# A change to a kernel

A Trainium2 kernel in Tile. Each change is traced through the code before it is run; then its result is given, and at the end why.

## The inputs

From the reference program:

~~~python
D_MODEL = 1024
BATCH = 1
SEQ = 256
DEPTH = 2
N_META = 16
BLOCK = 128
PAD = BLOCK - N_META
ROPE_THETA = 10000.0
NORM_EPS = 1e-6
MASK_VALUE = -1e30
MLA_HEADS = 8
MLA_Q_LORA = 256
MLA_KV_LORA = 128
MLA_NOPE = 64
MLA_ROPE = 32
MLA_V = 64
MLA_QK = MLA_NOPE + MLA_ROPE
SB_HEADS = 8
SB_HEAD_DIM = 64
DIFF_HEADS = 4
DIFF_HEAD_DIM = 64
DIFF_V_DIM = 2 * DIFF_HEAD_DIM
N_BRANCHES = 3
MLA_OUT = MLA_HEADS * MLA_V
SB_OUT = SB_HEADS * SB_HEAD_DIM
DIFF_QK = DIFF_HEADS * 2 * DIFF_HEAD_DIM
DIFF_OUT = DIFF_HEADS * DIFF_V_DIM
BRANCH_WIDTH = MLA_OUT + SB_OUT + DIFF_OUT
D_FF = 4 * D_MODEL
IN_SIZES = (MLA_Q_LORA, MLA_KV_LORA, MLA_ROPE,
            SB_OUT, SB_OUT, SB_OUT,
            DIFF_QK, DIFF_QK, DIFF_OUT,
            N_BRANCHES * D_MODEL)
IN_COLS = sum(IN_SIZES)
GRID_W = 64
CTX_LEN = 256
N_MIXERS = 4
MIX_RET, MIX_NAT, MIX_POOL, MIX_SWA = 0, 1, 2, 3
N_RET = len(range(MIX_RET, DEPTH, N_MIXERS))
N_NAT = len(range(MIX_NAT, DEPTH, N_MIXERS))
def setup_inputs(seed=0):
    out = dict(first_inputs(seed))
    for name, value in second_inputs(seed + 1).items():
        if name != "x":
            out[name + "_2"] = value
    return out
def setup_inputs(seed=0):
    import zlib
    import numpy as np
    out = dict(_drawn_inputs(seed))
    spreads = {}
    factors = {'ln1_g': 2.728,
     'mla_cq_norm_g': 8.0,
     'mla_ckv_norm_g': 8.0,
     'mla_q_norm_g': 8.0,
     'mla_k_norm_g': 8.0,
     'diff_q_norm_g': 5.307,
     'diff_k_norm_g': 5.942,
     'diff_lambda': 3.595,
     'diff_out_norm_g': 5.27,
     'gate_b': 8.0,
     'b_mod_2': 8.0,
     'norm_g_2': 8.0,
     'ret_gn_g_2': 8.0,
     'nat_rpb_2': 64.0,
     'final_norm_g_2': 8.575}
    for name, (base, spread) in spreads.items():
        noise = np.random.default_rng([zlib.crc32(name.encode()), seed]).standard_normal(out[name].shape)
        drawn = base * np.exp(spread * noise) if base else spread * noise
        out[name] = jnp.asarray(drawn.astype(out[name].dtype))
    for name, factor in factors.items():
        out[name] = (out[name] * factor).astype(out[name].dtype)
    return out
~~~

## The kernel

This version passes the check below. Parts that the changes do not touch are left out, as marked.

~~~python
import math
from contextlib import ExitStack
import numpy as np
import concourse.bass as bass
import concourse.tile as tile
from concourse import mybir
F32 = mybir.dt.float32
F32R = mybir.dt.float32r
BF16 = mybir.dt.bfloat16
AF = mybir.ActivationFunctionType
ALU = mybir.AluOpType
AX = mybir.AxisListType
PSUM = bass.MemoryType.PSUM
P = 128
D = 1024
KC = D // P
T = 256
G0, G1, G2, G3 = 32, 80, 48, 48
NM = 16
NT = NM + T
DEPTH = 2
F1 = 4096
F2 = 2816
THIRDS = ((0, 8), (8, 15), (15, 22))
NEG = -1e30
EPS = 1e-6
RAW = 4
ACT_SET = "natural_log_exp_and_others"
def blocks(w, n):
    k, m = w.shape
    return np.ascontiguousarray(
        w.reshape(k // P, P, m // n, n).transpose(2, 1, 0, 3)
    ).reshape(m // n, P, (k // P) * n)
def wide(w):
    return np.ascontiguousarray(np.stack([blocks(w[:512], 256), blocks(w[512:], 256)], axis=1))
def quarters(w):
    return np.ascontiguousarray(np.stack([blocks(w[256 * i:256 * i + 256], 512) for i in range(4)], axis=1))
def cols(v):
    return np.ascontiguousarray(v.reshape(-1, P).T)
def rep(v):
    return np.ascontiguousarray(np.broadcast_to(v.reshape(1, -1), (P, v.size)))
def zpad(w, axis):
    shape = list(w.shape)
    shape[axis] = 1
    return np.concatenate([w, np.zeros(shape, w.dtype)], axis=axis)
def feat(x):
    return np.ascontiguousarray(x.T.reshape(KC, P, -1).transpose(1, 0, 2))
P64 = np.concatenate([np.arange(0, 16), np.arange(32, 48), np.arange(16, 32), np.arange(48, 64)])
SWAP16 = [(i + 16) % 32 for i in range(32)]
def constants_1():
    f = np.float32
    idx = np.arange(P)
    out = {}
    out["ident"] = np.eye(P)
    out["ones64"] = (idx[:, None] // 64 == idx[None, :] // 64) * 1.0
    out["tri"] = (idx[:, None] > idx[None, :]) * -1.0
    out["nones"] = -np.ones((P, P))
    pos = np.arange(NT).astype(f)
    def angles(d):
        half = d // 2
        inv = np.exp(f(-math.log(10000.0)) * (f(2.0) * np.arange(half, dtype=f) / f(d)), dtype=f)
        return (inv[:, None] * pos[None, :]).astype(np.float64)
    a = angles(32)
    out["cosm"] = np.concatenate([np.ones((64, NT)), np.cos(a), np.cos(a), np.zeros((32, NT))])
    out["sinm"] = np.concatenate([np.zeros((64, NT)), -np.sin(a), np.sin(a), np.zeros((32, NT))])
    a = angles(64)
    c, d = np.cos(a), np.sin(a)
    out["cosd"] = np.tile(np.concatenate([c[:16], c[:16], c[16:], c[16:]]), (2, 1))
    out["sind"] = np.tile(np.concatenate([-d[:16], d[:16], -d[16:], d[16:]]), (2, 1))
    q = idx[:, None]
    s1 = np.where(np.arange(NT)[None, :] <= 144 + q, 0.0, NEG)
    s0 = np.where(np.arange(144)[None, :] <= 16 + q, 0.0, NEG)
    sm = np.where(np.arange(16)[None, :] <= q, 0.0, NEG)
    out["masks"] = np.concatenate([s1, s0, sm], axis=1)
    k = idx[:, None]
    b0 = np.where(k < np.arange(NT)[None, :], 0.0, NEG)
    b1 = np.where(128 + k < np.arange(128, NT)[None, :], 0.0, NEG)
    b2 = np.where(256 + k < np.arange(256, NT)[None, :], 0.0, NEG)
    out["maskb"] = np.concatenate([b0, b1, b2], axis=1)
    return out
def constants_2():
    f = np.float32
    out = {}
    i = np.arange(T)[None, :]
    for kt in range(2):
        j = kt * P + np.arange(P)[:, None]
        out[f"diff{kt}"] = i - j
    inv = f(10000.0) ** (-np.arange(0, 256, 2, dtype=f) / f(256))
    a = (inv[:, None] * np.arange(T).astype(f)[None, :]).astype(np.float64)
# ... lines 90 to 94 left out
def pack(items):
    off, parts, n = {}, [], 0
    for name, a in items:
        a = np.asarray(a, np.float32)
        off[name] = (n, n + a.shape[1])
        n += a.shape[1]
        parts.append(a)
    return np.ascontiguousarray(np.concatenate(parts, axis=1)), off
def nat_bias(rpb):
    h = rpb.shape[0]
    src = np.concatenate([rpb.reshape(h, 15 * 31), np.full((h, 1), NEG, rpb.dtype)], axis=1)
    q = np.arange(T)
    r, c = q[:, None] // 64, q[:, None] % 64
    a, cc = q[None, :] // 64, q[None, :] % 64
    start = np.clip(c - 8, 0, 48)
    inside = (cc >= start) & (cc < start + 16)
    idx = np.where(inside, (a - r + 7) * 31 + np.clip(cc - c + 15, 0, 30), 15 * 31)
    b = np.take(src, idx.reshape(-1), axis=1).reshape(h, 2, P, T)
    return np.ascontiguousarray(b.transpose(0, 2, 1, 3)).reshape(h, P, 2 * T)
def layout(inp):
    g = {k: np.asarray(v) for k, v in inp.items()}
    arr, off = {}, {}
    arr["x1"] = feat(np.concatenate([g["meta_tokens"], g["x"][0]], axis=0))
    arr["ctx"] = feat(g["ctx_2"][0])
    dfp = (np.arange(16)[:, None] * 64 + P64[None, :]).reshape(-1)
    cidx = np.concatenate([
# ... lines 121 to 132 left out
        uk = np.take(u, kidx, axis=1).reshape(P, 4, 256).transpose(1, 0, 2)
        wmla.append(np.concatenate([uq, uk], axis=2))
        wuv.append(np.take(u, vidx, axis=1))
        wbr.append(np.concatenate([blocks(g["w_branch"][l][b * 512:(b + 1) * 512], 256) for b in range(3)], axis=0))
        wout.append(blocks(g["w_out"][l], P))
        wf1.append(blocks(g["w_ff1"][l], P))
        wf2.append(np.stack([blocks(g["w_ff2"][l][b * 1024:(b + 1) * 1024], P) for b in range(4)]))
    for name, w in (("win", win), ("wmla", wmla), ("wuv", wuv), ("wbr", wbr), ("wout", wout),
                    ("wf1", wf1), ("wf2", wf2)):
        arr[name] = np.ascontiguousarray(np.stack(w))
    arr["wmod"] = np.ascontiguousarray(g["w_mod_2"].transpose(0, 2, 1)).reshape(DEPTH, 72, P, D)
    arr["cvec"] = np.ascontiguousarray(np.stack([g["c_2"][0], g["c_ctx_2"]]))
    fidx = np.concatenate([
        np.concatenate([np.arange(f * P, f * P + P), F2 + np.arange(f * P, f * P + P)]) for f in range(F2 // P)])
    arr["fin"] = np.stack([
        blocks(np.take(g["ffn_w_in_2"][l, s], fidx, axis=1), P) for l in range(DEPTH) for s in range(2)])
    for n, (lo, hi) in enumerate(THIRDS):
        arr[f"fout{n}"] = np.stack([
            blocks(g["ffn_w_out_2"][l, s][lo * P:hi * P], P) for l in range(DEPTH) for s in range(2)])
    ridx = np.concatenate([
        np.concatenate([np.arange(h * 256, h * 256 + 256), 1024 + np.arange(h * 256, h * 256 + 256),
                        2048 + np.arange(h * 512, h * 512 + 512), 4096 + np.arange(h * 512, h * 512 + 512)])
        for h in range(4)])
    w = np.take(g["ret_w_in_2"][0], ridx, axis=1)
    arr["rin"] = blocks(
        np.concatenate([w.reshape(D, 4, 1536)[:, :, :512], w.reshape(D, 4, 1536)[:, :, 1024:]], axis=2)
        .reshape(D, 4096), P)
    arr["rinv"] = quarters(w.reshape(D, 4, 1536)[:, :, 512:1024].reshape(D, 2048))
    arr["rout"] = np.stack([blocks(g["ret_w_out_2"][0][b * 512:(b + 1) * 512], 256) for b in range(4)])
    arr["nqkv"] = blocks(g["nat_w_qkv_2"][0][:, :2 * D], P)
    arr["nv"] = wide(g["nat_w_qkv_2"][0][:, 2 * D:])
    arr["nwo"] = blocks(g["nat_w_o_2"][0], P)
    arr["nbias"] = nat_bias(g["nat_rpb_2"][0])
    con1 = constants_1()
    arr["con0"], off["con0"] = pack([(n, con1.pop(n)) for n in ("ident", "masks", "maskb")])
    arr["con1"], off["con1"] = pack(con1.items())
    arr["con2"], off["con2"] = pack(constants_2().items())
    v = []
    for l in range(DEPTH):
        v.append((f"ln1{l}", cols(g["ln1_g"][l])))
        v.append((f"ln2{l}", cols(g["ln2_g"][l])))
        v.append((f"cq{l}", cols(g["mla_cq_norm_g"][l])))
        v.append((f"ckv{l}", cols(g["mla_ckv_norm_g"][l])))
        for nm, key in (("mq", "mla_q_norm_g"), ("mk", "mla_k_norm_g")):
            v.append((f"{nm}{l}", np.concatenate([g[key][l], np.zeros(32, np.float32)])[:, None]))
        v.append((f"dq{l}", np.tile(g["diff_q_norm_g"][l][P64], 2)[:, None]))
        v.append((f"dk{l}", np.tile(g["diff_k_norm_g"][l][P64], 2)[:, None]))
        v.append((f"do{l}", g["diff_out_norm_g"][l][:, None]))
        v.append((f"gb{l}", cols(g["gate_b"][l])))
        v.append((f"bm{l}", cols(g["b_mod_2"][l])))
        v.append((f"ng{l}", np.concatenate([cols(g["norm_g_2"][l, j]) for j in range(3)], axis=1)))
    v.append(("gn", cols(g["ret_gn_g_2"][0])))
    v.append(("fg", cols(g["final_norm_g_2"])))
    v.append(("dec", np.concatenate([rep(g["ret_decay_f_2"][0]), rep(g["ret_decay_b_2"][0])], axis=1)))
    arr["vec"], off["vec"] = pack(v)
    arr["lam"] = g["diff_lambda"].reshape(DEPTH, 256)
    return arr, off
def body(tc, a, off, outs, stop=None):
    nc = tc.nc
    act, dve, pool, pe = nc.scalar, nc.vector, nc.gpsimd, nc.tensor
    uid = [0]
    def tl(pl, shape, tag, dt=F32, bufs=None):
        uid[0] += 1
        kw = {} if bufs is None else {"bufs": bufs}
        return pl.tile(shape, dt, tag=tag, name=f"{tag}_{uid[0]}", **kw)
    def mk(name, bufs=1, **k):
        return tc.tile_pool(name=name, bufs=bufs, **k)
# ... lines 200 to 208 left out
    W = NT
    act.preload_act_table_set(ACT_SET)
    def acc(shape):
        return tl(ps, shape, "acc", bufs=3)
    def att(shape):
        return tl(ps, shape, "att", bufs=3)
    def nrm(shape):
        return tl(ps, shape, "nr", bufs=2)
    vec = tl(cpool, [P, a["vec"].shape[1]], "vec")
    nc.scalar.dma_start(vec, a["vec"])
    x = [tl(xpool, [P, NT], f"x{k}") for k in range(KC)]
    def V(name, i=None):
        lo, hi = off["vec"][name]
        return vec[:, lo:hi] if i is None else vec[:, lo + i:lo + i + 1]
# ... lines 223 to 226 left out
    onesr = tl(cpool, [P, P], "onesr", F32R)
    act.activation(onesr, ones, AF.Copy)
    ident = tl(cpool, [P, P], "ident")
    identb = tl(cpool, [P, P], "identb", BF16)
# ... lines 231 to 237 left out
    def constants():
        nc.sync.dma_start(con1, a["con1"])
        for dst, name in ((ones64r, "ones64"), (trir, "tri"), (nonesr, "nones")):
            act.activation(dst, c1[name], AF.Copy)
        con0 = tl(wpool, [P, 1024], "raw", bufs=RAW)
        nc.sync.dma_start(con0[:, :a["con0"].shape[1]], a["con0"])
        for name, dst in (("ident", ident), ("ident", identb), ("masks", masks), ("maskb", maskb)):
            lo, hi = off["con0"][name]
            dve.tensor_copy(dst, con0[:, lo:hi])
    mod = [(tl(cpool, [P, 2, 72], f"mod{l}"), tl(cpool, [P, 2, 24], f"amod{l}"), tl(cpool, [P, 2, 24], f"gmod{l}"))
           for l in range(DEPTH)]
    def shift(l, v, j, k):
        return mod[l][0][:, v, j * 24 + k:j * 24 + k + 1]
    def A(l, v, j, k):
        return mod[l][1][:, v, j * 8 + k:j * 8 + k + 1]
    def G(l, v, j, k):
        return mod[l][2][:, v, j * 8 + k:j * 8 + k + 1]
    def silu_part(i):
        if i == 0:
            nc.sync.dma_start(cs, a["cvec"].partition_broadcast(P))
        c = cs[:, i // 2, (i % 2) * 512:(i % 2) * 512 + 512]
        t = tl(wpool, [P, 1024], "raw", bufs=RAW)[:, :512]
        sigmoid(t, c)
        dve.tensor_tensor(c, c, t, ALU.mult)
# ... lines 262 to 298 left out
    def step():
        if todo:
            f, *args = todo.pop(0)
            f(*args)
    def pace(every):
        done[:] = [0, every]
    def finish(l, j):
        while len(todo) > (DEPTH - l) * 72 - 24 * (j + 1):
            step()
    gap = []
    def load_w(src):
        done[0] += 1
        if done[1] and done[0] % done[1] == 0:
            step()
        n = src.shape[-1]
        raw = tl(wpool, [P, 1024], "raw", bufs=RAW)
        nc.sync.dma_start(raw[:, :n], src)
        if not gap:
            gap.append(tl(wpool, [P, 48], "gap"))
        hi = tl(wpool, [P, 1024], "whi", F32R, bufs=4)
        lo = tl(wpool, [P, 1024], "wlo", F32R, bufs=4)
        act.activation(hi[:, :n], raw[:, :n], AF.Copy)
        dve.tensor_tensor(lo[:, :n], raw[:, :n], hi[:, :n].bitcast(F32), ALU.subtract)
        return hi, lo
    def cut(pair, c):
        return pair[0][:, c], pair[1][:, c]
    def mm3(out, w, x, start, stop):
        pe.matmul(out, w[0], x[0], start=start, stop=False)
        pe.matmul(out, w[1], x[0], start=False, stop=False)
        pe.matmul(out, w[0], x[1], start=False, stop=stop)
    def mmw(out, w, xs, base=0, stride=P, first=True, last=True):
        m = len(xs)
        for k, x_ in enumerate(xs):
            o = base + k * stride
            mm3(out, cut(w, slice(o, o + P)), x_, first and k == 0, last and k == m - 1)
    def lead(ws, xs, parts):
        N = max(c.stop for c in parts)
        ps_ = [acc([P, N]) for _ in ws]
        for c in parts:
            for k, x_ in enumerate(xs):
                for p, w in zip(ps_, ws):
                    mm3(p[:, c], cut(w, slice(k * P, k * P + P)), cut(x_, c), k == 0, k == KC - 1)
        return ps_
    queue, late = [], []
    def fill():
        d = late[:]
        late.clear()
        if queue:
            queue.pop(0)()
        for f in d:
            f()
    def put(f, *args):
        queue.append(lambda: f(*args))
    def weave(gens, lag):
        gens, live, n = list(gens), [], 0
        while gens or live:
            if gens and n % lag == 0:
                live.append(gens.pop(0))
            live = [g for g in live if next(g, live) is not live]
            fill()
            n += 1
        while queue or late:
            fill()
    def split(src, hi, lo):
        act.activation(hi, src, AF.Copy)
        dve.tensor_tensor(lo, src, hi.bitcast(F32), ALU.subtract)
    def rstd(ss, n, N):
        t = tl(small, [P, W if N > T else T], "rln", bufs=2)
        act.activation(t[:, :N], ss, AF.Ln, bias=eps, scale=1.0 / n)
        r = tl(small, [P, W if N > T else T], "rstd", bufs=2)
        act.activation(r[:, :N], t[:, :N], AF.Exp, scale=-0.5)
        return r[:, :N]
    def sigmoid(dst, src, **k):
        act.activation(dst, src, AF.Exp, scale=-1.0, **k)
        act.activation(dst, dst, AF.Ln, bias=1.0)
        act.activation(dst, dst, AF.Exp, scale=-1.0)
    class Sq:
        def __init__(self, parts):
            self.parts, self.N, self.acc, self.last, self.r = parts, parts[-1].stop, None, {}, {}
        def add(self, *xs, eng=pool):
            N = self.N
# ... lines 380 to 390 left out
        def end(self, i, *xs):
            for x_ in xs:
                n = x_.shape[-1]
                s = tl(small, [P, min(W, NT)], "sqp", bufs=4 if W > NT else 1)
                act.activation(s[:, :n], x_, AF.Square)
                if x_ is xs[-1]:
                    self.last[i] = s[:, :n]
                else:
                    c = self.acc[:, self.parts[i]]
                    dve.tensor_tensor(c, c, s[:, :n], ALU.add)
        def rstd(self, i):
            if i not in self.r:
                self.close(i)
            return self.r[i]
        def close(self, i):
            c = self.parts[i]
            n = c.stop - c.start
            p = nrm([P, n])
            pe.matmul(p, ones, self.acc[:, c], start=True, stop=False)
            pe.matmul(p, ones, self.last[i], start=False, stop=True)
            self.r[i] = rstd(p, D, n)
    def htiles():
        return [(tl(hp, [P, W], f"hh{k}", F32R), tl(hp, [P, W], f"hl{k}", F32R)) for k in range(KC)]
    HW = 320
    class Grown:
        def __init__(self, g, c0, N, o=0):
            self.g, self.c0, self.N, self.o = g, c0, N, o
            self.sq, self.h = Sq([slice(0, N)]), []
        def add(self, k):
            d = x[k][:, self.c0:self.c0 + self.N]
            t = [tl(hp, [P, HW], f"{n}{k}", F32R)[:, self.o:self.o + self.N] for n in ("hl", "hh")][::-1]
            act.activation(t[0], d, AF.Copy, scale=V(self.g, k))
            dve.scalar_tensor_tensor(t[1], d, V(self.g, k), t[0].bitcast(F32), ALU.mult, ALU.subtract)
            self.h.append(tuple(t))
        def square(self, k, eng=pool):
            d = x[k][:, self.c0:self.c0 + self.N]
            if k < KC - 1:
                self.sq.add(d, eng=eng)
            else:
                self.sq.end(0, d)
        def rstd(self, pl):
            r = tl(pl, [P, self.N], "rnorm")
            dve.tensor_copy(r, self.sq.rstd(0))
            return r
    first = []
    def dense(src, xs):
        p = acc([P, xs[0][0].shape[-1]])
        mmw(p, first.pop(0) if first else load_w(src), xs)
        return p
    def block1_layer(l, grown):
        q0 = 0 if l == 0 else NM
        Q = NT - q0
# ... lines 443 to 456 left out
        def sq_of(p, N):
            s = tl(small, [P, W], "sq", bufs=2)
            act.activation(s[:, :N], p, AF.Square)
            return s[:, :N]
        def sq2_of(p, N):
            s = sq_of(p, N)
            t = [tl(small, [P, W], n, F32R, bufs=2)[:, :N] for n in ("sqh", "sql")]
            split(s, *t)
            return t
        def ssum(om, parts, N):
            p = nrm([P, N])
            parts = [t for s in parts for t in s]
            for i, s in enumerate(parts):
                pe.matmul(p, om, s, start=i == 0, stop=i == len(parts) - 1)
            return p
        def scaled(p, t, r):
            dve.tensor_tensor(t, p, r, ALU.mult)
            return t
# ... lines 475 to 493 left out
        def rope(p, N, g, cos, sin, dst):
            c0 = NT - N
            act.activation(dst, p, AF.Copy, scale=g)
            t = tl(small, [P, W], "t2", bufs=2)
            dve.stream_shuffle(t[:, :N], dst, SWAP16)
            pool.tensor_tensor(t[:, :N], t[:, :N], sin[:, c0:], ALU.mult)
            dve.tensor_tensor(dst, dst, cos[:, c0:], ALU.mult)
            pool.tensor_tensor(dst, dst, t[:, :N], ALU.add)
        toks = ((0, NM), (NM, P), (NM + P, P))
        def vtiles():
            return tl(ap, [NM, 512], "vm", bufs=2), tl(ap, [P, 2, 512], "vl", bufs=2)
# ... lines 505 to 508 left out
        SW = 432 if l == 0 else 416
        def qscale(s, om, m, n, scale):
            p = nrm([P, ns, m])
            for i, (c, _, t0) in enumerate(segs):
                pe.matmul(p[:, i], s[:, t0 - q0:t0 - q0 + P], om, start=True, stop=True)
            r = tl(mini, [P, 3, 2], "qs", bufs=10)
            act.activation(r[:, :ns, :m], p, AF.Ln, bias=eps, scale=1.0 / n)
            act.activation(r[:, :ns, :m], r[:, :ns, :m], AF.Exp, scale=-0.5)
            dve.tensor_scalar(r[:, :ns, :m], r[:, :ns, :m], scale, None, op0=ALU.mult)
            return r
        def scores(q, k, rows):
            S = att([P, SW])
            pe.matmul(S, identb, masks[:, :SW], start=True, stop=False)
            for i, (c, n, t0) in enumerate(segs):
                pe.matmul(S[:, c:c + n], q[rows, t0 - q0:t0 - q0 + P], k[rows, 0:n], start=False, stop=i == ns - 1)
            return S
# ... lines 525 to 537 left out
        def transposed(e):
            A_ = att([P, 384])
# ... lines 540 to 542 left out
            B = att([NM, Q])
# ... lines 544 to 552 left out
        def attend(heads, v):
            o = NM - q0
            for out, c, n, (As, Bs) in heads:
                pe.matmul(out, v[0][:, c:c + n], Bs[:, :Q], start=True, stop=False)
            for out, c, n, (As, Bs) in heads:
                pe.matmul(out[:, o:Q], v[1][:, 0, c:c + n], As[:, 0:256], start=False, stop=False)
            for out, c, n, (As, Bs) in heads:
                pe.matmul(out[:, o + P:Q], v[1][:, 1, c:c + n], As[:, 256:384], start=False, stop=True)
        outs_ = {}
        def out_tile(n):
            outs_[n] = (tl(ap, [P, Q], "oh", F32R, bufs=6), tl(ap, [P, Q], "ol", F32R, bufs=6))
            return outs_[n]
        full = slice(0, P)
        va, vb = vtiles(), vtiles()
        def mla_values():
            w = load_w(a["wuv"][l])
            for i, (t0, n) in enumerate(toks):
                p = acc([n, 512])
                mm3(p, cut(ckvn, slice(t0, t0 + n)), cut(w, slice(0, 512)), True, True)
                if i == 0:
                    dve.tensor_copy(va[0], p)
                else:
                    act.activation(va[1][:, i - 1], p, AF.Copy)
        def mla_pair(b):
# ... lines 577 to 618 left out
            O = att([P, Q])
            attend([(O[64 * hh:64 * hh + 64], *heads[hh]) for hh in range(2)], va)
            split(O, *out_tile(b))
        def values(n, i, vt, toks):
            p = dense(a["win"][l, n + i], ha)
            f = tl(small, [P, W], "vf", bufs=2)
            scaled(p, f[:, :NT], ra)
            def turn():
                tp = acc([P, 3 * P])
                for ti, (t0, n) in enumerate(toks):
                    pe.transpose(tp[:n, ti * P:ti * P + P], f[:, t0:t0 + n], ident)
                c = i * P
                m, o = (0, 1) if toks[0][1] == NM else (2, 0)
                dve.tensor_copy(vt[1][:, :, c:c + P],
                                tp[:, o * P:(o + 2) * P].rearrange("p (t f) -> p t f", t=2))
                dve.tensor_copy(vt[0][:, c:c + P], tp[:NM, m * P:m * P + P])
            late.append(turn)
        sbq, sbk = {}, {}
        def sb_q(i):
            p = dense(a["win"][l, 4 + i], hq)
            sbq[i] = tl(ap, [P, Q], f"sbq{i}")
            dve.scalar_tensor_tensor(sbq[i], p, 0.125, rq, ALU.mult, ALU.mult)
        def sb_k(i):
            p = dense(a["win"][l, 8 + i], ha)
            sbk[i] = tl(ap, [P, NT], f"sbk{i}")
            scaled(p, sbk[i], ra)
        gates = {}
        def gate(br, i):
            p = dense(a["win"][l, 28 + 8 * br + i], hq)
            gt = tl(ap, [P, Q], "gate1" if br else "gate0", bufs=8)
            sigmoid(gt, scaled(p, gt, rq), bias=ngb[:, 8 * br + i:8 * br + i + 1])
            gates[br, i] = gt
        held = {}
        def branch(br, j):
            if j % 2 == 0:
                held[br] = load_w(a["wbr"][l, 4 * br + j // 2])
            p = acc([P, Q])
            mmw(p, held[br], [outs_[4 * br + i] for i in range(4)], (j % 2) * P, 256)
            g = gates[br, j]
            dve.tensor_tensor(g, p, g, ALU.mult)
            if br:
                pool.tensor_tensor(gates[0, j], gates[0, j], g, ALU.add)
        dfq, dfk = {}, {}
        on64 = c1["ones64"].rearrange("p (m f) -> p m f", m=2)[:, :, 0]
        def df_q(i):
            p = scaled(dense(a["win"][l, 16 + i], hq), tl(small, [P, W], "vf", bufs=2)[:, :Q], rq)
            s = sq_of(p, Q)
            t = tl(ap, [P, Q], "mq", bufs=4)
            rope(p, Q, V(f"dq{l}"), c1["cosd"], c1["sind"], t)
            def stats():
                dfq[i] = (t, qscale(s, on64, 2, 64, 0.125))
            late.append(stats)
        def df_k(i):
            p = scaled(dense(a["win"][l, 20 + i], ha), tl(small, [P, W], "vf", bufs=2)[:, :NT], ra)
            s = sq2_of(p, NT)
            t = tl(ap, [P, NT], "mk", bufs=4)
            rope(p, NT, V(f"dk{l}"), c1["cosd"], c1["sind"], t)
            def stats():
                rs = rstd(ssum(ones64r, [s], NT), 64, NT)
                dve.tensor_tensor(t, t, rs, ALU.mult)
                dfk[i] = t
            late.append(stats)
        ktl = ((2 * P, 416, NM), (P, NT, NT - P), (0, 0, NT))
        def sb_pair(h2):
            ls, ys = [], []
            for hh in range(2):
                rows = slice(64 * hh, 64 * hh + 64)
                Z = att([P, 432])
# ... lines 687 to 692 left out
                L = tl(ap, [P, 432], "e", bufs=4)
# ... lines 694 to 697 left out
                Y = tl(ap, [P, 432], "e", bufs=4)
# ... lines 699 to 704 left out
            for L, Y in zip(ls, ys):
                S = nrm([P, 432])
# ... lines 707 to 715 left out
            O = att([P, Q])
# ... lines 717 to 737 left out
        def df_head(hd):
            S = [scores(dfq[hd][0], dfk[hd], slice(64 * i, 64 * i + 64)) for i in range(2)]
# ... lines 740 to 749 left out
            O = att([P, Q])
# ... lines 751 to 775 left out
        for i in range(8):
            put(branch, 0, i)
        for i in range(4):
            put(df_q, i)
            put(df_k, i)
            put(values, 24, i, vd, toks)
        for i in range(8):
            put(gate, 1, i)
        weave([sb_pair(h) for h in range(4)], 4)
        for i in range(8):
            put(branch, 1, i)
        for i in range(8):
            put(gate, 2, i)
        weave([df_head(h) for h in range(4)], 2)
        for i in range(8):
            branch(2, i)
        mq = []
        for j in range(KC):
            lo = tl(ap, [P, Q], "mq", F32R, bufs=4) if j % 2 else tl(ap, [P, NT], "mk", F32R, bufs=4)[:, :Q]
            mq.append((tl(ap, [P, Q], "gate1", F32R, bufs=8), lo))
            split(gates[0, j], *mq[j])
        def close(k, p, c0, dst, grown):
            dve.tensor_tensor(x[k][:, dst:dst + Q], x[k][:, c0:c0 + Q], p, ALU.add)
            if grown:
                grown.add(k)
                grown.square(k)
        grown = Grown(f"ln2{l}", q0, Q)
        for j in range(KC):
            close(j, dense(a["wout"][l, j], mq), q0, q0, grown)
        ea.close()
        ef = ExitStack()
        fp = ef.enter_context(mk(f"ff{l}"))
        r = grown.rstd(fp)
        tl(fp, [P, G0 if Q > T else G1], "gap")
        us = []
        for i in range(32):
            p = dense(a["wf1"][l, i], grown.h)
            u = tl(fp, [P, Q], "relu", bufs=2)
            dve.scalar_tensor_tensor(u, p, 0.0, r, ALU.max, ALU.mult)
            act.activation(u, u, AF.Square)
            us.append([tl(fp, [P, HW if Q > T else T], f"{n}{i}", F32R)[:, :Q] for n in ("uh", "ul")])
            split(u, *us[i])
        grown = Grown(f"ln1{l + 1}", 0, NT, HW - NT) if l == 0 else None
        for j in range(KC):
            p = acc([P, Q])
            for b in range(4):
                mmw(p, load_w(a["wf2"][l, b, j]), us[8 * b:8 * b + 8], first=b == 0, last=b == 3)
            close(j, p, q0, 0, grown)
        ef.close()
        return grown
    pace(7)
    first.append(load_w(a["win"][0, 0]))
    for k in range(KC):
        nc.sync.dma_start(x[k], a["x1"][:, k])
    first += [load_w(a["win"][0, i]) for i in (1, 2)]
    grown = Grown("ln10", 0, NT)
    for k in range(KC):
        grown.add(k)
    for k in range(KC):
        grown.square(k, dve)
    for l in range(DEPTH):
        grown = block1_layer(l, grown)
    es1.close()
    if stop == 1:
        for k in range(KC):
            nc.sync.dma_start(outs[0][:, k], x[k][:, 0:T])
        es.close()
        return
    es2 = ExitStack()
    W = 512
    small = es2.enter_context(mk("small2", 2))
    xcp = es2.enter_context(mk("xres2"))
    hp = es2.enter_context(mk("hp2"))
    tl(xcp, [P, 80], "gap")
    xc = [tl(xcp, [P, T], f"xc{k}") for k in range(KC)]
    for k in range(KC):
        nc.scalar.dma_start(xc[k], a["ctx"][:, k])
    xs = [[t[:, 0:T] for t in x], xc]
    LAT, CTX = 0, 1
    both = (LAT, CTX)
    STREAMS = [slice(0, T), slice(T, 2 * T)]
    def ada(l, j, sq, vs):
        o1 = 48 if len(vs) == 1 else 0
        h = [cut(t, slice(o1, o1 + T * len(vs))) for t in htiles()]
        for i, c in enumerate(sq.parts):
            n = c.stop - c.start
            v = vs[c.start // T]
            o = c.start % T
            r = sq.rstd(i)
            for k in range(KC):
                t = tl(small, [P, T], "xn", bufs=3)
                dve.scalar_tensor_tensor(t[:, :n], xs[v][k][:, o:o + n], A(l, v, j, k), r, ALU.mult, ALU.mult)
                act.activation(h[k][0][:, c], t[:, :n], AF.Identity, bias=shift(l, v, j, k))
                dve.scalar_tensor_tensor(h[k][1][:, c], t[:, :n], shift(l, v, j, k), h[k][0][:, c].bitcast(F32),
                                         ALU.add, ALU.subtract)
        return h
    def grow(l, j, vs, prod, sq=None):
        N = T * len(vs)
        def close(k, p, i):
            d = xs[vs[i]][k]
            dve.scalar_tensor_tensor(d, p[:, i * T:i * T + T], G(l, vs[i], j, k), d, ALU.mult, ALU.add)
            return d
        for k in range(KC - 2 if sq else KC):
            p = acc([P, N])
            prod(k)(p, slice(0, N))
            ds = [close(k, p, i) for i in range(len(vs))]
            if sq:
                sq.add(*ds)
        if sq:
            tail = [(k, prod(k), acc([P, N])) for k in (KC - 2, KC - 1)]
            for i, c in enumerate(sq.parts):
                for k, f, p in tail:
                    f(p, c)
                sq.end(i, *[close(k, p, i) for k, f, p in tail])
                sq.close(i)
    def ffn(l, s, j, sq, vs, nparts, every=2):
        N = T * len(vs)
        h = ada(l, j, sq, vs)
        nsq = Sq(nparts)
        pace(0)
        with mk(f"ffn{l}{s}") as fp:
            for n, (lo, hi) in enumerate(THIRDS):
                us = []
                if n == 0 and N == T:
                    tl(fp, [P, G2], "gap")
                for f in range(lo, hi):
                    if f == 3:
                        pace(every)
                    w = [load_w(a["fin"][2 * l + s, 2 * f + i]) for i in range(2)]
                    if f == 0:
                        pa, pb = lead(w, h, sq.parts)
                    else:
                        pa, pb = acc([P, N]), acc([P, N])
                        mmw(pa, w[0], h)
                        mmw(pb, w[1], h)
                    g = tl(fp, [P, N], "sig", bufs=2)
                    sigmoid(g, pa)
                    dve.tensor_tensor(g, pa, g, ALU.mult)
                    dve.tensor_tensor(g, pb, g, ALU.mult)
                    u = [tl(fp, [P, N], n_, F32R, bufs=12) for n_ in ("uh", "ul")]
                    split(g, *u)
                    us.append(u)
                def prod(k):
                    w = load_w(a[f"fout{n}"][2 * l + s, k])
                    if n == 2 and k == 2:
                        pace(0)
                    return lambda p, c: mmw(p[:, c], w, [cut(u, c) for u in us])
                grow(l, j, vs, prod, nsq if n == 2 else None)
        return nsq
    def token_major(w, h, t, p):
        for k in range(KC):
            c = slice((k % 4) * 256, (k % 4) * 256 + 256)
            mm3(p, cut(h[k], slice(t * P, t * P + P)), cut(w[k // 4], c), k == 0, k == KC - 1)
    def retention(sq):
        l, j = 0, 1
# ... lines 931 to 935 left out
        h = ada(l, j, sq, both)
        nsq = Sq(STREAMS)
        def decay(hd):
            lf, nlb = lg[:, hd:hd + 1], nlg[:, 4 + hd:5 + hd]
            cd = []
            for kt in range(2):
                t = tl(rp, [P, 2 * T], f"cd{kt}")
                df = c2[f"diff{kt}"]
                u = tl(small, [P, T], "xn", bufs=3)
                act.activation(t[:, :T], df, AF.Exp, scale=lf, bias=lg256[:, hd:hd + 1])
# ... lines 946 to 954 left out
            return cd
        def project(hd):
            qk = []
            for cs_, sn, sc in (("cosr", "sinr", 1.0), ("cosk", "sink", 1.0 / 16)):
                w = [load_w(a["rin"][8 * hd + 2 * len(qk) + i]) for i in range(2)]
                if hd == 0 and not qk:
                    pp = lead(w, h, sq.parts)
                else:
                    pp = [acc([P, 2 * T]) for _ in w]
                    for p, w_ in zip(pp, w):
                        mmw(p, w_, h)
                parts = []
                for i in range(2):
                    d = tl(small, [P, W], "pd", bufs=2)
                    act.activation(d[:, T:], pp[i][:, T:], AF.Copy, scale=sc)
                    u = tl(small, [P, T], "xn", bufs=3)
                    dve.tensor_tensor(d[:, :T], pp[i][:, :T], c2[cs_], ALU.mult)
                    dve.tensor_tensor(u, pp[1 - i][:, :T], c2[sn], ALU.mult)
                    dve.tensor_tensor(d[:, :T], d[:, :T], u, ALU.subtract if i == 0 else ALU.add)
                    t = (tl(rp, [P, 2 * T], f"ra{2 * len(qk) + i}", F32R), tl(rp, [P, 2 * T], f"rb{2 * len(qk) + i}", F32R))
                    split(d, *t)
                    parts.append(t)
                qk.append(parts)
            return qk
        def vtiles():
            return [(tl(rp, [P, 2 * T], f"rvh{t}", F32R), tl(rp, [P, 2 * T], f"rvl{t}", F32R)) for t in range(4)]
        def value(hd, vh):
            w = [load_w(a["rinv"][hd, i]) for i in range(4)]
            for t in range(4):
                p = acc([P, 512])
                for k in range(KC):
                    c = slice((k % 2) * 512, (k % 2) * 512 + 512)
                    mm3(p, cut(h[k], slice(t * P, t * P + P)), cut(w[k // 2], c), k == 0, k == KC - 1)
                split(p, *vh[t])
        def gate(hd, i):
            p = dense(a["rin"][8 * hd + 4 + i], h)
            t = tl(rp, [P, 2 * T], f"sg{i}")
            sigmoid(t, p)
            dve.tensor_tensor(t, p, t, ALU.mult)
            return t
        def scores(cd, qk):
            pt = []
            for kt in range(4):
                N = T if kt < 2 else 2 * T
                S = att([P, N])
                for c in range(2):
                    mm3(S, cut(qk[1][c], slice(kt * P, kt * P + P)), cut(qk[0][c], slice(0, N)), c == 0, c == 1)
                u = tl(small, [P, W], "pd", bufs=2)
                dve.tensor_tensor(u[:, :N], S, cd[kt % 2][:, 2 * T - N:], ALU.mult)
                t = (tl(rp, [P, N], f"pth{kt}", F32R), tl(rp, [P, N], f"ptl{kt}", F32R))
                act.activation(t[0], u[:, :N], AF.Copy)
                (pool if kt < 2 else dve).tensor_tensor(t[1], u[:, :N], t[0].bitcast(F32), ALU.subtract)
                pt.append(t)
            return pt
        def outputs(pt, vh):
            on = []
            for qt in range(4):
                O = (att if qt < 3 else nrm)([P, 512])
                kts = range(4) if qt < 2 else range(2, 4)
                for n, kt in enumerate(kts):
                    mm3(O, cut(pt[kt], slice(qt * P, qt * P + P)), vh[kt], n == 0, n == len(kts) - 1)
                st = tl(mini, [P, 6], "bst")
                dve.bn_stats(st, O)
# ... lines 1018 to 1021 left out
                act.activation(rs, rs, AF.Exp, scale=-0.5)
                t = tl(rp, [P, 512], f"on{qt}")
                dve.tensor_scalar(t, O, mv[:, 0:1], rs, op0=ALU.subtract, op1=ALU.mult)
                on.append(t)
            return on
        def gated(hd, on, sg):
            ot = []
            for c in range(4):
                tp = (att if c < 3 else nrm)([P, 512])
                for qt in range(4):
                    pe.transpose(tp[:, qt * P:qt * P + P], on[qt][:, c * P:c * P + P], ident)
                u = tl(small, [P, W], "pd", bufs=2)
                dve.scalar_tensor_tensor(u, tp, V("gn", 4 * hd + c), sg[c], ALU.mult, ALU.mult)
                t = (tl(rp, [P, 512], f"ra{c}", F32R), tl(rp, [P, 512], f"rb{c}", F32R))
                split(u, *t)
                ot.append(t)
            return ot
        def read_out(hd, ot):
            ws = {}
            def prod(k):
                if hd == 3 and k == 2:
                    pace(0)
                if k % 2 == 0:
                    ws[k // 2] = load_w(a["rout"][hd, k // 2])
                w = ws[k // 2]
                return lambda p, c: mmw(p[:, c], w, [cut(t, c) for t in ot], (k % 2) * P, 256)
            grow(l, j, both, prod, nsq if hd == 3 else None)
        cd, qk, vh = decay(0), project(0), vtiles()
        value(0, vh)
        pace(2)
        sg = [gate(0, 0)]
        for hd in range(4):
            pt = scores(cd, qk)
            sg += [gate(hd, i) for i in (1, 2)]
            on = outputs(pt, vh)
            sg.append(gate(hd, 3))
            ot = gated(hd, on, sg)
            if hd < 3:
                vh = vtiles()
                value(hd + 1, vh)
            read_out(hd, ot)
            if hd < 3:
                cd, qk = decay(hd + 1), project(hd + 1)
                sg = [gate(hd + 1, 0)]
        er.close()
        return nsq
    def nat(sq):
        l, j = 1, 1
        en = ExitStack()
        np_ = en.enter_context(mk("nat"))
        h = ada(l, j, sq, both)
        hl = [cut(t, slice(0, T)) for t in h]
        qs_, ks_, os_ = {}, {}, {}
        vs_ = [tl(np_, [P, D], f"nv{t}") for t in range(4)]
        def query(i, p):
            qs_[i] = tl(np_, [P, T], "nq", bufs=3)
            act.activation(qs_[i], p, AF.Copy, scale=0.125)
        def key(i, p):
            ks_[i] = tl(np_, [P, 2 * T], "nk", bufs=3)
            act.activation(ks_[i], p, AF.Copy)
        def project(i):
            if i not in qs_:
                query(i, dense(a["nqkv"][i], hl))
            key(i, dense(a["nqkv"][8 + i], h))
        def values(b):
            w = [load_w(a["nv"][b, i]) for i in range(2)]
            for t in range(4):
                p = acc([P, T])
                token_major(w, h, t, p)
                act.activation(vs_[t][:, b * T:b * T + T], p, AF.Copy)
        O = {}
        def unit(h2, qt):
            es_ = []
            Ss = [att([P, 2 * T]) for _ in range(2)]
            for hh in range(2):
                rows = slice(64 * hh, 64 * hh + 64)
                pe.matmul(Ss[hh], qs_[h2][rows, qt * P:qt * P + P], ks_[h2][rows, :], start=True, stop=True)
            for hh in range(2):
                S = Ss[hh]
                bias = tl(np_, [P, T], "nb", bufs=4)
                nc.sync.dma_start(bias, a["nbias"][2 * h2 + hh, :, qt * T:qt * T + T])
                dve.tensor_tensor(S[:, :T], S[:, :T], bias, ALU.add)
                mx = tl(mini, [P, 1], "mx1")
                dve.tensor_reduce(mx, S, axis=AX.X, op=ALU.max)
                dve.tensor_scalar(mx, mx, -1.0, None, op0=ALU.mult)
                e = tl(np_, [P, 2 * T], "ne", bufs=4)
                sm = tl(mini, [P, 1], "sm1")
                act.activation(e, S, AF.Exp, bias=mx, accum_out=sm)
                dve.reciprocal(sm, sm)
                dve.tensor_scalar(e, e, sm, None, op0=ALU.mult)
                es_.append(e)
            yield
            pts = []
            for e in es_:
                tp = nrm([P, 4, P])
                for kt in range(4):
                    pe.transpose(tp[:, kt], e[:, kt * P:kt * P + P], ident)
                PT = tl(np_, [P, 4, P], "npt", bufs=4)
                act.activation(PT, tp, AF.Copy)
                pts.append(PT)
            yield
            if qt == 0:
                O[h2] = acc([P, T])
            for kt in range(4):
                for hh in range(2):
                    c = 64 * (2 * h2 + hh)
                    pe.matmul(O[h2][64 * hh:64 * hh + 64, qt * P:qt * P + P], vs_[kt][:, c:c + 64], pts[hh][:, kt],
                              start=kt == 0, stop=kt == 3)
            if qt == 1:
                if h2 == 0:
                    tl(np_, [P, G3], "gap")
                os_[h2] = [tl(np_, [P, T], f"{n}{h2}", F32R) for n in ("noh", "nol")]
                split(O[h2], *os_[h2])
        for i, p in enumerate(lead([load_w(a["nqkv"][i]) for i in range(2)], hl, [slice(0, T)])):
            query(i, p)
        project(0)
        pace(2)
        for m in range(4):
            put(values, m)
            put(project, 2 * m + 1)
            if m < 3:
                put(project, 2 * m + 2)
                put(lambda: None)
        weave([unit(h2, qt) for h2 in range(8) for qt in range(2)], 1)
        os_ = [os_[i] for i in range(8)]
        nsq = Sq([slice(0, T)])
        def prod(k):
            w = load_w(a["nwo"][k])
            return lambda p, c: mmw(p[:, c], w, [cut(o, c) for o in os_])
        grow(l, j, (LAT,), prod, nsq)
        en.close()
        return nsq
    pace(2)
    finish(0, 0)
    class Start:
        parts = STREAMS[::-1]
        sqs = []
        def rstd(self, i):
            return self.sqs[i].rstd(0)
    sq = Start()
    for v in (CTX, LAT):
        t = Sq([slice(0, T)])
        for k in range(KC - 1):
            t.add(xs[v][k])
        t.end(0, xs[v][KC - 1])
        t.rstd(0)
        sq.sqs.append(t)
    sq = ffn(0, 0, 0, sq, both, STREAMS)
    finish(0, 1)
    sq = retention(sq)
    finish(0, 2)
    sq = ffn(0, 1, 2, sq, both, STREAMS)
    finish(1, 0)
    sq = ffn(1, 0, 0, sq, both, STREAMS)
    finish(1, 1)
    sq = nat(sq)
    finish(1, 2)
    sq = ffn(1, 1, 2, sq, (LAT,), [slice(0, T)])
    r = sq.rstd(0)
    with mk("fin") as fp:
        for lo, hi in ((0, 3), (3, 6), (6, 8)):
            t = tl(fp, [P, hi - lo, T], f"fin{lo}")
            for k in range(lo, hi):
                d = t[:, k - lo]
                if k in (1, 4):
                    pool.tensor_tensor(d, xs[LAT][k], r, ALU.mult)
                    act.activation(d, d, AF.Copy, scale=V("fg", k))
                else:
                    dve.scalar_tensor_tensor(d, xs[LAT][k], V("fg", k), r, ALU.mult, ALU.mult)
            nc.sync.dma_start(outs[0][:, lo:hi], t)
    es2.close()
    es.close()
def kernel(**inputs):
    import concourse.bacc as _bacc
    from concourse.bass_utils import run_bass_kernel_spmd as _run
    arrays, off = layout(inputs)
    nc = _bacc.Bacc("TRN2", target_bir_lowering=False, num_devices=1)
    feed, args = {}, {}
    for name, v in arrays.items():
        feed[f"in_{name}_dram"] = v
        args[name] = nc.dram_tensor(f"in_{name}_dram", v.shape, mybir.dt.from_np(v.dtype), kind="ExternalInput").ap()
    out = nc.dram_tensor("out_0_dram", (P, KC, T), F32, kind="ExternalOutput").ap()
# ... lines 1204 to 1209 left out
~~~

## The check

Each version is built for the chip and then run in the instruction-level simulator with its race detector on. The run must end, and the outputs must be finite and agree with the reference within bounds. A version can fail by a data race, a semaphore race, a deadlock, NaN or inf, wrong values, a read of memory that it has not written, or a refusal by the build. The simulator fills memory that was never written with NaN and refuses most reads of bytes that still belong to an earlier tile. Tile gives a tile its slot at its first write; tiles of one tag take their slots in the order in which the code first writes them, while other ready work may be reordered; a deadlock over slots is found when the kernel is built.

## Change 1, to the kernel above

~~~diff
--- before.py
+++ after.py
@@ -160,7 +160,9 @@
     arr["rinv"] = quarters(w.reshape(D, 4, 1536)[:, :, 512:1024].reshape(D, 2048))
     arr["rout"] = np.stack([blocks(g["ret_w_out_2"][0][b * 512:(b + 1) * 512], 256) for b in range(4)])
     arr["nqkv"] = blocks(g["nat_w_qkv_2"][0][:, :2 * D], P)
-    arr["nv"] = wide(g["nat_w_qkv_2"][0][:, 2 * D:])
+    w = g["nat_w_qkv_2"][0][:, 2 * D:]
+    arr["nv0"] = quarters(w[:, :512])
+    arr["nv1"] = wide(w[:, 512:])
     arr["nwo"] = blocks(g["nat_w_o_2"][0], P)
     arr["nbias"] = nat_bias(g["nat_rpb_2"][0])
     con1 = constants_1()
@@ -869,14 +871,14 @@
                 dve.scalar_tensor_tensor(h[k][1][:, c], t[:, :n], shift(l, v, j, k), h[k][0][:, c].bitcast(F32),
                                          ALU.add, ALU.subtract)
         return h
-    def grow(l, j, vs, prod, sq=None):
+    def grow(l, j, vs, prod, sq=None, pre={}):
         N = T * len(vs)
         def close(k, p, i):
             d = xs[vs[i]][k]
             dve.scalar_tensor_tensor(d, p[:, i * T:i * T + T], G(l, vs[i], j, k), d, ALU.mult, ALU.add)
             return d
         for k in range(KC - 2 if sq else KC):
-            p = acc([P, N])
+            p = pre[k][1] if k in pre else acc([P, N])
             prod(k)(p, slice(0, N))
             ds = [close(k, p, i) for i in range(len(vs))]
             if sq:
@@ -1079,17 +1081,27 @@
         def key(i, p):
             ks_[i] = tl(np_, [P, 2 * T], "nk", bufs=3)
             act.activation(ks_[i], p, AF.Copy)
-        def project(i):
-            if i not in qs_:
-                query(i, dense(a["nqkv"][i], hl))
+        def project_q(i):
+            query(i, dense(a["nqkv"][i], hl))
+        def project_k(i):
             key(i, dense(a["nqkv"][8 + i], h))
-        def values(b):
-            w = [load_w(a["nv"][b, i]) for i in range(2)]
+        def values_half():
+            w = [load_w(a["nv0"][0, i]) for i in range(4)]
             for t in range(4):
+                p = acc([P, 512])
+                for k in range(KC):
+                    c = slice((k % 2) * 512, (k % 2) * 512 + 512)
+                    mm3(p, cut(h[k], slice(t * P, t * P + P)), cut(w[k // 2], c), k == 0, k == KC - 1)
+                act.activation(vs_[t][:, :512], p, AF.Copy)
+        wv = {}
+        def values(b, ts):
+            if b not in wv:
+                wv[b] = [load_w(a["nv1"][b, i]) for i in range(2)]
+            for t in ts:
                 p = acc([P, T])
-                token_major(w, h, t, p)
-                act.activation(vs_[t][:, b * T:b * T + T], p, AF.Copy)
-        O = {}
+                token_major(wv[b], h, t, p)
+                act.activation(vs_[t][:, 512 + b * T:512 + b * T + T], p, AF.Copy)
+        PT = {}
         def unit(h2, qt):
             es_ = []
             Ss = [att([P, 2 * T]) for _ in range(2)]
@@ -1111,44 +1123,52 @@
                 dve.tensor_scalar(e, e, sm, None, op0=ALU.mult)
                 es_.append(e)
             yield
-            pts = []
-            for e in es_:
+            for hh, e in enumerate(es_):
                 tp = nrm([P, 4, P])
                 for kt in range(4):
                     pe.transpose(tp[:, kt], e[:, kt * P:kt * P + P], ident)
-                PT = tl(np_, [P, 4, P], "npt", bufs=4)
-                act.activation(PT, tp, AF.Copy)
-                pts.append(PT)
+                if (h2, hh) not in PT:
+                    PT[h2, hh] = tl(np_, [P, 4, T], f"npt{hh}", bufs=2)
+                act.activation(PT[h2, hh][:, :, qt * P:qt * P + P], tp, AF.Copy)
             yield
             if qt == 0:
-                O[h2] = acc([P, T])
+                return
+            O = acc([P, T])
             for kt in range(4):
                 for hh in range(2):
                     c = 64 * (2 * h2 + hh)
-                    pe.matmul(O[h2][64 * hh:64 * hh + 64, qt * P:qt * P + P], vs_[kt][:, c:c + 64], pts[hh][:, kt],
-                              start=kt == 0, stop=kt == 3)
-            if qt == 1:
-                if h2 == 0:
-                    tl(np_, [P, G3], "gap")
-                os_[h2] = [tl(np_, [P, T], f"{n}{h2}", F32R) for n in ("noh", "nol")]
-                split(O[h2], *os_[h2])
+                    pe.matmul(O[64 * hh:64 * hh + 64], vs_[kt][:, c:c + 64], PT[h2, hh][:, kt], start=kt == 0, stop=kt == 3)
+            if h2 == 0:
+                tl(np_, [P, G3], "gap")
+            os_[h2] = [tl(np_, [P, T], f"{n}{h2}", F32R) for n in ("noh", "nol")]
+            split(O, *os_[h2])
         for i, p in enumerate(lead([load_w(a["nqkv"][i]) for i in range(2)], hl, [slice(0, T)])):
             query(i, p)
-        project(0)
+        values_half()
+        project_k(0)
         pace(2)
-        for m in range(4):
-            put(values, m)
-            put(project, 2 * m + 1)
-            if m < 3:
-                put(project, 2 * m + 2)
-                put(lambda: None)
+        for i in range(1, 8):
+            put(project_k, i)
+            if i == 4:
+                put(values, 0, range(4))
+            if i < 7:
+                put(project_q, i + 1)
+        put(values, 1, (0, 1))
+        put(values, 1, (2, 3))
+        pre = {}
+        def begin(k):
+            w, p = load_w(a["nwo"][k]), acc([P, T])
+            mmw(p, w, [os_[i] for i in range(6)], last=False)
+            pre[k] = w, p
+        for k in range(2):
+            put(begin, k)
         weave([unit(h2, qt) for h2 in range(8) for qt in range(2)], 1)
-        os_ = [os_[i] for i in range(8)]
         nsq = Sq([slice(0, T)])
         def prod(k):
-            w = load_w(a["nwo"][k])
-            return lambda p, c: mmw(p[:, c], w, [cut(o, c) for o in os_])
-        grow(l, j, (LAT,), prod, nsq)
+            m = 6 if k in pre else 0
+            w = pre[k][0] if m else load_w(a["nwo"][k])
+            return lambda p, c: mmw(p[:, c], w, [cut(os_[i], c) for i in range(m, 8)], m * P, first=not m)
+        grow(l, j, (LAT,), prod, nsq, pre)
         en.close()
         return nsq
     pace(2)
~~~

### Trace

**1. Hunks, in order.**
- `layout`: array `nv` becomes `nv0` (`quarters`, first 512 value columns) and `nv1` (`wide`, last 512). DRAM shapes only.
- `grow`: new argument `pre`. PSUM tag `acc` may already hold a begun tile.
- `project` is split into `project_q` and `project_k` (tags `nq`, `nk`).
- `values_half` loads four weights (`whi`, `wlo`, `raw`) and writes `vs_[t][:, :512]`. `values(b, ts)` writes columns from 512 and keeps weights in `wv`.
- `unit`: `PT` becomes two tags `npt0`, `npt1`, 2 slots each, shape [P, 4, 256]. The output product runs only for `qt == 1`.
- The queue is rebuilt. `begin` starts two output projections, and `prod` finishes them.

**2. Shapes of the new arrays.** `w[:, :512]` is 1024 by 512. `quarters` calls `blocks(w[256 * i:256 * i + 256], 512)`, giving (1, 128, 1024), stacked to (1, 4, 128, 1024). `a["nv0"][0, i]` is [128, 1024], which fits `raw`. Quarter i holds contraction chunks 2i and 2i+1, and `w[k // 2]` with offset `(k % 2) * 512` picks chunk k. `wide(w[:, 512:])` gives (2, 2, 128, 1024). `nv1[b, i]` holds chunks 4i to 4i+3 at stride 256, which `token_major` indexes by `w[k // 4]` and `(k % 4) * 256`. Both match. The rebinding of `w` comes after the last use of the retention weight.

**3. `values_half` and weight slots.** Are four live weights too many? `whi` and `wlo` have `bufs=4`. The two `lead` weights are read by matmuls already issued ahead, so their slots free. Four fit. The output `acc([P, 512])` is 2048 bytes, one bank. It writes columns 0 to 511 of all four `vs_` tiles before `weave` starts.

**4. Order in `weave`.** With lag 1, `if gens and n % lag == 0` adds one unit at every tick. Unit u, with u = 2·h2 + qt, therefore runs its scores at tick u, its transposes at tick u+1 and its output product at tick u+2. `fill()` follows the list comprehension in the same tick and pops exactly one item. So queue item n is emitted after all unit work of tick n.

The items, by number, are: 0 k1, 1 q2, 2 k2, 3 q3, 4 k3, 5 q4, 6 k4, 7 values(0, all), 8 q5, 9 k5, 10 q6, 11 k6, 12 q7, 13 k7, 14 values(1, (0, 1)), 15 values(1, (2, 3)), 16 begin(0), 17 begin(1).

**5. Are queries and keys there in time?** Head pair h2 first reads at tick 2·h2.
- h2 = 1, tick 2: k1 is item 0, q1 came from `lead`.
- h2 = 4, tick 8: q4 item 5, k4 item 6.
- h2 = 5, tick 10: q5 item 8, k5 item 9.
- h2 = 7, tick 14: q7 item 12, k7 item 13.

All precede. The three slots of `nq` and `nk` also turn over: q5 at item 8 takes the slot of q2, last read at tick 5.

**6. Are the values there in time?** The product for h2 runs in unit 2·h2+1, at tick 2·h2+3, and reads `vs_[kt][:, c:c + 64]` for kt 0 to 3 with `c = 64 * (2 * h2 + hh)`.
- h2 = 0, tick 3: columns 0 to 127, from `values_half`.
- h2 = 3, tick 9: columns 384 to 511, the same source.
- h2 = 4, tick 11: columns 512 to 639, block b = 0, item 7. Present.
- h2 = 5, tick 13: columns 640 to 767, item 7. Present.
- h2 = 6, tick 15: columns 768 to 895, block b = 1. `vs_[0]` and `vs_[1]` come from item 14. `vs_[2]` and `vs_[3]` come from item 15, which is emitted by the `fill()` at the end of tick 15, after this product.
- h2 = 7, tick 17: columns 896 to 1023, items 14 and 15. Present.

**7. Does anything else cover h2 = 6?** Unit 13 is (6, 1). It enters at n = 13, gives its first yield there, its second at n = 14, and passes the second yield at n = 15. The comprehension `live = [g for g in live if next(g, live) is not live]` runs before `fill()`. The queue starts empty, because the previous `weave` drains it, and no item calls `put`. The only writers of `vs_[2][:, 768:896]` are the activation in `values` for b = 1, t = 2, and the same for t = 3. Neither has been issued when the matmuls with kt = 2 and kt = 3 are.

Tile derives dependencies from the order in which instructions are traced, so the later write becomes a write after read and is held behind the matmul. It cannot be moved ahead to supply it. The two tiles have slots already, from `values_half`, but columns 768 to 1023 of them carry no write. The matmul reads 256 bytes per partition and head that are either NaN fill or bytes of an earlier pool's tile. The failure is certain on every schedule.

**8. `PT` slots and writes.** The tile for h2 is first written at tick 2·h2+1 (qt 0, columns 0 to 127), then at tick 2·h2+2 (columns 128 to 255), and is read at tick 2·h2+3. Both halves are filled before the read. Tick 2·h2+3 also writes the next tile, which takes the second slot.

**9. The product's PSUM flags.** `O[64 * hh:64 * hh + 64]` opens two groups in one bank, on partitions 0–63 and 64–127. The Trainium skill's PSUM page says a `first_mm` clears only the bank on the quadrants written, and these are different quadrants. The interleaved groups stay separate.

**10. `begin`, `pre` and `acc`.** begin(0) at tick 16 reads `os_[0]` to `os_[5]`; pair 5 was split at tick 13. Three `acc` slots then hold begin(0), O of h2 = 7 at tick 17, and begin(1). The third frees by the split. `prod` resumes at base `6 * P` with `first=False`, and the bank is whole to its tile, so the accumulation continues. Two weights stay held out of four. Nothing stalls here.

**11. Space.** `npt` grows from 8 KiB to 16 KiB per partition. The total depends on pools whose lines are left out, so it cannot be formed.

**12. Weighing.** Layout, queries, keys, slots and the split accumulation hold. The value block b = 1 for token tiles 2 and 3 comes one tick late for pair 6. That is met on every schedule. The space question remains open but has no evidence for it. The first failure forecast is the matmul's read of unwritten columns of `vs_[2]`, ahead of any NaN reaching an output.

Verdict before the run: it reads memory that it has not written, or goes out of bounds (chance of passing: 4 in 100).

### Result

The version read memory that it had not written, or went out of bounds.

~~~text
RuntimeError: Attempt to read data for sbuf tensor nv2_4833_24918 (id: 3988) accessed memory that's potentially conflicting with
  - uh_4565_23449 (line 199, 
~~~

## Trying a fix

Step 6 found it. `nv2_4833_24918`, id 3988, is `vs_[2]`, read for pair 6 at tick 15 before item 15 writes it; `uh_4565_23449` is the earlier tile there, and line 199 belongs to it. The message is cut. Item 14 must supply all four.

~~~diff
--- before.py
+++ after.py
@@ -1154,6 +1154,5 @@
             if i < 7:
                 put(project_q, i + 1)
-        put(values, 1, (0, 1))
-        put(values, 1, (2, 3))
+        put(values, 1, range(4))
         pre = {}
         def begin(k):
~~~

All four token tiles of block 1 are now traced at tick 14, before pair 6's product at tick 15. `begin` moves to ticks 15 and 16, after pair 5's split at tick 13. Its two `acc` tiles leave one slot for pair 7, and two of four weight slots stay held. No tile grows, and the build already passed. Wrong values that the first fault hid remain the main risk, a small one. Chance of passing: 90 in 100.

The patched version passed the check.

The run confirms the cure: with all four token tiles in item 14, no read of unwritten bytes is left and the outputs agree; the patched version was not run on a chip. The patch gives up the split of block 1 over two queue entries, so `wv` and `ts` remain but no longer serve a split. Both `begin` items move one tick earlier. No other product of `unit` precedes its values.

## Why change 1 failed

The deciding rule is the code's own emission order: `weave` advances the units before `fill()` pops one item, and Tile takes dependencies from traced order, so a write traced after a read cannot supply it. Before the change each `values(m)` wrote all four tiles in one item; the last, for m = 3, was item 12, ahead of pair 6's first product at tick 14.

By the code a chip would be harmed: the matmul would use stale bytes and give pair 6 wrong outputs. No chip run shows it.

The trace in hindsight. Steps 4 and 6 decided it and hold on recount, as does step 7's point that a later write cannot be moved ahead of the read. Step 7 left open whether the bytes were NaN fill or an earlier tile's; the message settles it as an earlier tile's. Its claim that no item calls `put` rests partly on left-out lines, since `load_w` can run `todo` functions. The space doubt of step 11 is settled, since the simulator reached this read and the patched version passed with the same `npt` tiles. No second fault showed.

To carry over. When items of a `weave` queue are split, added or moved, number the items again and check that each one is popped at a tick before the tick at which a unit reads what it writes (at least two ticks before, if it writes through `late`), because `fill()` runs after the units of the same tick and runs what an item puts in `late` only one tick later.
